# Transformer block with banded dilated attention, spatial gating and gated feed-forward

A Trainium2 kernel in Tile, and a series of changes to it. Each change is traced through the code, then its result is given.

The kernel takes 2048 tokens in four chunks of 512, normalises each chunk and projects it through `w_in` into queries, keys and values that go to DRAM scratch, and a gating pair. Matrix operands are split into `F32R` hi and lo tiles, and each projection weight passes through `wtile`: a DMA into `w_raw`, a ScalarE copy into `hi`, a VectorE subtraction into `lo`, then matmuls over four PSUM banks in `group`. Attention runs per half sequence `x` and per head: `scores` fills `S` tiles and a running maximum `macc`, and `mix` turns them into weighted values while `scores` of the next head is advanced between its steps. `out_proj`, `ffn_up` and `ffn_down` finish each chunk, the first and last through `out_rows`, which normalises rows and adds the residual. Semaphores are generated from the tile accesses, and the slots of each tag limit how far one stage may run ahead of another.

## The inputs

The reference program's inputs, by name, type and shape:

~~~text
x: float32 [1, 2048, 1024]
positions: int32 [1, 2048]
pre_mix_norm: float32 [1, 1024]
w_in: float32 [1, 1024, 2560]
sgu_ln_gain: float32 [1, 512]
sgu_ln_bias: float32 [1, 512]
sgu_w_spatial: float32 [1, 8, 128, 128]
sgu_b_spatial: float32 [1, 8, 128]
attn_out_norm: float32 [1, 512]
sgu_out_norm: float32 [1, 512]
w_out: float32 [1, 1024, 1024]
post_mix_norm: float32 [1, 1024]
pre_ffn_norm: float32 [1, 1024]
w_gate: float32 [1, 1024, 2816]
w_up: float32 [1, 1024, 2816]
w_down: float32 [1, 2816, 1024]
post_ffn_norm: float32 [1, 1024]
~~~

## The kernel

This version passes the check below. Parts that the changes do not touch are left out, as marked.

~~~python
from contextlib import ExitStack
from itertools import islice
import numpy as np
import concourse.bass as bass
import concourse.tile as tile
from concourse import mybir
from concourse.masks import make_identity
F32 = mybir.dt.float32
F32R = mybir.dt.float32r
I32 = mybir.dt.int32
AF = mybir.ActivationFunctionType
ALU = mybir.AluOpType
PSUM = bass.MemoryType.PSUM
DRAM = bass.MemoryType.DRAM
P = 128
SEQ = 2048
DM = 1024
NM = 4
TB = 512
NH = 8
HD = 64
DFF = 2816
NFF = DFF // P
KT = DM // P
NEG = -1.0e30
RMS_EPS = 1e-6
LN_EPS = 1e-5
PI = float(np.float32(3.1415925))
def _two_pi_parts(bits, n):
    rest, parts = 2.0 * np.pi, []
    for _ in range(n):
        e = np.floor(np.log2(rest))
        q = 2.0 ** (e - bits + 1)
        part = np.floor(rest / q) * q
        parts.append(float(part))
        rest -= part
    return parts + [float(np.float32(rest))]
def shape_constants():
    i = np.arange(P)
    d = i[None, :] - i[:, None]
    ln2 = 8.0 * np.log(2.0)
    def logmul(dl):
        m = ((dl >= 0) & (dl <= 128)).astype(int) + ((dl >= 0) & (dl % 4 == 0)).astype(int)
        return np.where(m == 0, NEG, np.where(m == 1, 0.0, ln2))
    m0, m1, m2 = (logmul(d + 128 * k) for k in range(3))
    q = np.arange(256)
    r, nq, ii = q // 64, (q // 32) % 2, q % 32
    dt = nq[None, :] * 128 + 4 * ii[None, :] + r[None, :] - i[:, None]
    p1 = np.where((dt >= 0) & (dt <= 128), 0.0, NEG)
    tril = (i[None, :] <= i[:, None]).astype(np.float64)
    freq = np.float32(500000.0) ** (-np.arange(0, 16, 2, dtype=np.float32) / np.float32(16))
    fcol = np.repeat(freq, 16)[:, None]
    return np.ascontiguousarray(
        np.concatenate([m2, m2, m1, m2, m0, m0, m1, p1, tril, fcol], axis=1).astype(np.float32))
W_RAW = 4
HP_W = 1000
HP_E = 1000
HP_Q = 200
HP_O = 100
HP_P = -20
LATE_TAIL = 4
WARM = 24
W_KEPT = 10
SU_AT = 1
XR = 2
PV_LAG = 1
GATE_LAG = 1
PV_BUF = 3
R1 = 1.2
R2 = 1.1
W_SPL = 4
# ... lines 72 to 74 left out
C_TRIL = 1152
C_FREQ = 1280
C_W = 1281
class Body:
    def __init__(self, tc, ctx, t):
        self.tc, self.nc, self.ctx, self.t = tc, tc.nc, ctx, t
        self.const = ctx.enter_context(tc.tile_pool(name="const", bufs=1))
        self.dram = ctx.enter_context(tc.tile_pool(name="scr", bufs=1, space=DRAM))
        self.psd = ctx.enter_context(tc.tile_pool(name="psd", bufs=4, space=PSUM))
        self.psq = ctx.enter_context(tc.tile_pool(name="psq", bufs=2, space=PSUM))
        self.psv = ctx.enter_context(tc.tile_pool(name="psv", bufs=2, space=PSUM))
        self.wp = ctx.enter_context(tc.tile_pool(name="wp", bufs=1))
        self.tiny = ctx.enter_context(tc.tile_pool(name="tiny", bufs=1))
        d = self.dram
        self.kT = [[d.tile([512, TB], F32, name=f"kT{m}_{s}") for s in range(2)] for m in range(NM)]
        self.qT = [[d.tile([512, TB], F32, name=f"qT{m}_{s}") for s in range(2)] for m in range(NM)]
        self.vD = [d.tile([NH, TB, P], F32, name=f"vD{m}") for m in range(NM)]
        self.wc = [[[d.tile([P, 512], F32, name=f"wc{c}_{k}_{s}") for s in range(2)] for k in range(KT)]
                   for c in range(5)]
        self.seen = [False] * 5
        self.h = [None] * NM
        self.su = {}
        self.r0 = [None] * NM
        self.r1 = [None] * NM
        self.fD = [d.tile([NFF, P, TB], F32, name=f"fD{m}") for m in range(NM)]
        self.aT = [d.tile([4, P, TB], F32, name=f"aT{m}") for m in range(NM)]
        self.sT = [d.tile([4, P, TB], F32, name=f"sT{m}") for m in range(NM)]
        self.x1 = [d.tile([TB, DM], F32, name=f"x1_{m}") for m in range(NM)]
        self.hD = d.tile([KT, 2, P, TB], F32, name="hD")
        self.rA = [d.tile([2 * TB], F32, name=f"rA{x}") for x in range(2)]
    def dma(self, out, in_):
        if out.dtype == F32R:
            out = out.bitcast(F32)
        if in_.dtype == F32R:
            in_ = in_.bitcast(F32)
        self.nc.sync.dma_start(out, in_)
    def rstd(self, ss, n, inv_n, eps, name, parts=P):
        v = self.nc.vector
        a = self.tiny.tile([parts, n], F32, name=name + "_a", tag="rs_a", bufs=3, padded_shape=[P, 32])
        y = self.tiny.tile([parts, n], F32, name=name + "_y", tag="rs_y", bufs=6, padded_shape=[P, 32])
        w = self.tiny.tile([parts, n], F32, name=name + "_w", tag="rs_w", bufs=3, padded_shape=[P, 32])
        v.tensor_scalar(a, ss, inv_n, eps, ALU.mult, ALU.add)
        v.tensor_scalar(y.bitcast(I32), a.bitcast(I32), 1, None, ALU.logical_shift_right)
        v.tensor_scalar(y.bitcast(I32), y.bitcast(I32), -1, 0x5F3759DF, ALU.mult, ALU.add)
        for _ in range(3):
            v.scalar_tensor_tensor(w, y, -0.5, y, ALU.mult, ALU.mult)
            v.tensor_tensor(w, w, a, ALU.mult)
            v.scalar_tensor_tensor(y, w, 1.5, y, ALU.add, ALU.mult)
        return y
    def wtile(self, src, perm=False, shape=None, save=None, pool=None, bufs=None):
        nc = self.nc
        pool, bufs = (pool, bufs) if pool else (self.wp, W_SPL)
        raw = self.wp.tile([P, 512], F32, name="w_raw", tag="w_raw", bufs=W_RAW)
        hi = pool.tile([P, 512], F32R, name="w_hi", tag="w_hi", bufs=bufs)
        lo = pool.tile([P, 512], F32R, name="w_lo", tag="w_lo", bufs=bufs)
        dst = raw if shape is None else raw.rearrange("p (a b) -> p a b", a=shape)
        self.dma(dst, src)
        if perm:
            rv = raw.rearrange("p (h a d) -> p a h d", h=8, a=8)
            hv = hi.rearrange("p (a h d) -> p a h d", h=8, a=8)
            lv = lo.rearrange("p (a h d) -> p a h d", h=8, a=8)
        else:
            rv, hv, lv = raw, hi, lo
        with self.tc.high_priority(HP_W):
            nc.scalar.copy(hv, rv)
            nc.vector.tensor_tensor(lv, rv, hv.bitcast(F32), ALU.subtract)
        if save is not None:
            self.dma(save[0], hi)
            self.dma(save[1], lo)
        return hi, lo
    def wcached(self, saved):
        nc = self.nc
        hi = self.wp.tile([P, 512], F32R, name="w_hi", tag="w_hi", bufs=W_SPL)
        lo = self.wp.tile([P, 512], F32R, name="w_lo", tag="w_lo", bufs=W_SPL)
        self.dma(hi, saved[0])
        self.dma(lo, saved[1])
        return hi, lo
    def group(self, nk, load, mms, evac, tail=2):
        nc = self.nc
        banks = [self.psd.tile([P, 512], F32, name="d", tag="d") for _ in range(4)]
        def emit(k, w, b):
            ops = mms(k, w, b)
            for j, (lhsT, rhs) in enumerate(ops):
                nc.tensor.matmul(banks[b], lhsT, rhs, start=(k == 0 and j == 0),
                                 stop=(k == nk - 1 and j == len(ops) - 1))
        for k in range(nk - tail):
# ... lines 161 to 171 left out
    def setup(self, pool):
        nc = self.nc
        c = self.const
        self.ident = c.tile([P, P], F32, name="ident")
        make_identity(nc, self.ident)
        self.su_pool = pool
    def setup_gains(self):
        nc, t, c, pool = self.nc, self.t, self.const, self.su_pool
        self.gT = c.tile([P, 40], F32, name="gT")
        gl = pool.tile([40, P], F32, name="gl")
        for off, name, n in ((0, "pre_mix_norm", 8), (8, "attn_out_norm", 4), (12, "sgu_out_norm", 4),
                             (16, "pre_ffn_norm", 8)):
            self.dma(gl[off:off + n], t[name].rearrange("o (k p) -> (o k) p", p=P))
        self.dma(gl[24:32], t["sgu_b_spatial"][0])
        ps = self.psq.tile([P, 512], F32, name="qk", tag="qk")
        nc.tensor.transpose(ps[:, 0:32], gl[0:32], self.ident[0:32, 0:32])
        nc.scalar.copy(self.gT[:, 0:32], ps[:, 0:32])
    def consts(self, pool):
        self.cst = self.const.tile([P, C_TRIL], F32, name="cst")
        self.cs0 = pool.tile([P, C_W - C_TRIL], F32, name="cs0")
        self.dma(self.cs0, self.t["consts"][:, C_TRIL:C_W])
    def trig(self, pool):
        nc, t, v = self.nc, self.t, self.nc.vector
        pi = pool.tile([P, P], I32, name="pos_i")
        for i in range(8):
            self.dma(pi[16 * i:16 * i + 16], t["positions"].rearrange("o (g t) -> (o g) t", t=P))
        a = pool.tile([P, P], F32, name="ang")
        k = pool.tile([P, P], F32, name="ang_k")
# ... lines 200 to 202 left out
        for scale, nparts in ((2048.0, 4), (1.0, 3)):
            v.tensor_scalar(k, a, float(1.0 / (2 * np.pi * scale)), magic, ALU.mult, ALU.add)
            v.tensor_scalar(k, k, -magic, None, ALU.add)
            for part in _two_pi_parts(7, nparts):
                v.scalar_tensor_tensor(a, k, -part * scale, a, ALU.mult, ALU.add)
        v.tensor_scalar(a, a, PI, -PI, ALU.min, ALU.max)
        nc.scalar.activation(k, a, AF.Abs)
        v.tensor_scalar(k, k, -1.0, float(np.pi / 2), ALU.mult, ALU.add)
        s = pool.tile([P, P], F32, name="sin_t")
        c = pool.tile([P, P], F32, name="cos_t")
        nc.scalar.activation(s, a, AF.Sin)
        nc.scalar.activation(c, k, AF.Sin)
        self.cosD = self.dram.tile([8, SEQ], F32, name="cosD")
        self.sinD = self.dram.tile([8, SEQ], F32, name="sinD")
        for src, dst in ((s, self.sinD), (c, self.cosD)):
            self.dma(dst.rearrange("i (g t) -> (i g) t", t=P), src)
    def spatial(self, pool):
        nc = self.nc
        w = pool.tile([P, 8, P], F32, name="wsp")
# ... lines 222 to 224 left out
        wsh = pool.tile([P, 8, P], F32R, name="wsh")
        wsl = pool.tile([P, 8, P], F32R, name="wsl")
        for half in range(2):
            ps = self.psq.tile([P, 512], F32, name="qk", tag="qk")
            for g in range(4):
                nc.tensor.transpose(ps[:, g * P:(g + 1) * P], w[:, 4 * half + g, :], self.ident)
            h = wsh[:, 4 * half:4 * half + 4, :].rearrange("p g i -> p (g i)")
            lo = wsl[:, 4 * half:4 * half + 4, :].rearrange("p g i -> p (g i)")
            nc.scalar.copy(h, ps)
            nc.vector.tensor_tensor(lo, ps, h.bitcast(F32), ALU.subtract)
        self.wsD = self.dram.tile([P, 2, 8, P], F32, name="wsD")
        self.dma(self.wsD[:, 0], wsh)
        self.dma(self.wsD[:, 1], wsl)
    def prep(self, src, pool, tag, gcol, hi, lo, r=None, first=False):
        nc = self.nc
        def load(n):
            xs[n] = pool.tile([P, 4, 512], F32, name="xs", tag=tag[0], bufs=tag[1])
            for j in range(4):
                self.dma(xs[n][:, j, :], src[j * P:(j + 1) * P, 512 * n:512 * n + 512])
                yield
        xs = [None, None]
        if r is None:
            ss = self.tiny.tile([P, 2, 4], F32, name="ss", tag="ss", bufs=4)
# ... lines 248 to 255 left out
            if first:
                ps = self.psq.tile([P, 512], F32, name="qk", tag="qk")
                for i in range(WARM):
                    nc.tensor.transpose(ps[:, (i % 4) * P:(i % 4 + 1) * P], xs[1][:, i % 4, 0:P], self.ident)
            nc.vector.tensor_tensor(ss[:, 0, :], ss[:, 0, :], ss[:, 1, :], ALU.add)
            r = self.rstd(ss[:, 0, :], 4, 1.0 / DM, RMS_EPS, "nr")
        for n in range(2):
# ... lines 263 to 266 left out
            for kt in range(4 * n, 4 * n + 4):
                ps = self.psq.tile([P, 512], F32, name="qk", tag="qk")
                c = (kt % 4) * P
                for j in range(4):
                    nc.tensor.transpose(ps[:, j * P:(j + 1) * P], xs[n][:, j, c:c + P], self.ident)
                g = self.gT[:, gcol + kt:gcol + kt + 1]
                nc.scalar.activation(hi[kt], ps, AF.Copy, scale=g)
                nc.vector.scalar_tensor_tensor(lo[kt], ps, g, hi[kt].bitcast(F32), ALU.mult, ALU.subtract)
                yield
    def stats(self, m, pool):
        nc = self.nc
        ss = self.tiny.tile([P, 2, 4], F32, name="ss", tag="ss", bufs=4)
        for n in range(2):
            for j in range(4):
                xr = pool.tile([P, 512], F32, name="xst", tag="xst", bufs=2)
# ... lines 282 to 286 left out
        self.r0[m] = self.tiny.tile([P, 4], F32, name="r0", tag="r0", bufs=2)
        nc.vector.tensor_copy(self.r0[m], r)
    def ip_load(self, c):
        first, self.seen[c] = not self.seen[c], True
        if not first:
            return lambda k: self.wcached(self.wc[c][k])
        w_in = self.t["w_in"][0].rearrange("(k p) c -> k p c", p=P)
        return lambda k: self.wtile(w_in[k, :, c * 512:(c + 1) * 512], save=self.wc[c][k])
    def ip_load2(self, c, pool):
        self.seen[c] = True
        w_in = self.t["w_in"][0].rearrange("(k p) c -> k p c", p=P)
        kept = {}
        def load(k):
            kept[k] = self.wtile(w_in[k, :, c * 512:(c + 1) * 512], perm=c < 2, pool=pool, bufs=W_KEPT)
            return kept[k]
        def again(k):
            for i in range(2):
                self.dma(self.wc[c][k][i], kept[k][i])
            return kept.pop(k)
        return load, again
    def ip_tiles(self, m, pool):
        self.h[m] = [[pool.tile([P, TB], F32R, name=n, tag=n, bufs=KT) for _ in range(KT)] for n in ("hh", "hl")]
        return self.h[m]
    def ip_start(self, m, pool, first=False):
        hh, hl = self.ip_tiles(m, pool)
        yield from self.prep(self.t["x"][0, m * TB:(m + 1) * TB], self.ip, ("big", 4), 0, hh, hl, self.r0[m], first)
    def ip_keep(self, m):
        for k in range(KT):
            for i in range(2):
                self.dma(self.hD[k, i], self.h[m][i][k])
                yield
        self.dma(self.cst, self.t["consts"][:, 0:C_TRIL])
    def ip_again(self, m):
        h = self.ip_tiles(m, self.ip)
        for k in range(KT):
            for i in range(2):
                self.dma(h[i][k], self.hD[k, i])
            yield
    def tok(self, m):
        hh, hl = self.h[m]
        def mms(k, w, b):
            s = slice(b * P, (b + 1) * P)
            return ((hh[k][:, s], w[0]), (hh[k][:, s], w[1]), (hl[k][:, s], w[0]))
        return mms
    def feat(self, m):
        hh, hl = self.h[m]
        def mms(k, w, b):
            s = slice(b * P, (b + 1) * P)
            return ((w[0][:, s], hh[k]), (w[0][:, s], hl[k]), (w[1][:, s], hh[k]))
        return mms
    def rotary(self, m, pool, tabs, n=1):
        rows = slice(m * TB, (m + 1) * TB)
        cs = pool.tile([P, TB], F32, name="cs", tag="cs", bufs=n)
        sn = pool.tile([P, TB], F32, name="sn", tag="sn", bufs=n)
        for half in range(2):
            for dst, src in ((cs, self.cosD), (sn, self.sinD)):
                self.dma(dst[64 * half:64 * half + 64], src[:, rows].unsqueeze(0).broadcast_to([8, 8, TB]))
        tabs[m] = cs, sn
    def ip_kq(self, m, sec, load, tabs):
        nc, pool, v = self.nc, self.ip, self.nc.vector
        scr = (self.qT, self.kT)[sec][m]
        def evac(b, ps):
            cs, sn = tabs[m]
            oh = pool.tile([P, TB], F32R, name="io", tag="io", bufs=4)
            ol = pool.tile([P, TB], F32R, name="io", tag="io", bufs=4)
            if sec == 0:
                ohv, olv, src = self.s4(oh), self.s4(ol), self.i4(ps)
            else:
                ohv, olv, src = oh, ol, ps
            if b == 0:
                u = pool.tile([P, TB], F32, name="rot", tag="io", bufs=4)
                w = pool.tile([P, TB], F32, name="rot", tag="io", bufs=4)
                v.scalar_tensor_tensor(u[0:64], ps[64:128], -1.0, sn[64:128], ALU.mult, ALU.mult)
                v.tensor_tensor(u[64:128], ps[0:64], sn[0:64], ALU.mult)
                v.tensor_tensor(w, ps, cs, ALU.mult)
                v.tensor_tensor(w, w, u, ALU.add)
                src = self.i4(w) if sec == 0 else w
            nc.scalar.copy(ohv, src)
            v.tensor_tensor(olv, src, ohv.bitcast(F32), ALU.subtract)
            self.dma(scr[0][b * P:(b + 1) * P, :], oh)
            self.dma(scr[1][b * P:(b + 1) * P, :], ol)
        yield from self.group(KT, load, self.feat(m), evac)
    def ip_v(self, m, load):
        nc, pool, v = self.nc, self.ip, self.nc.vector
        def evac(b, ps):
            pv = ps.rearrange("p (h e d) -> p h e d", h=4, e=2)
            for e in range(2):
                vo = pool.tile([P, 4, 2, HD], F32R, name="io", tag="io", bufs=4)
                nc.scalar.copy(vo[:, :, e, :], pv[:, :, e, :])
                v.tensor_tensor(vo[:, :, 1 - e, :], pv[:, :, e, :], vo[:, :, e, :].bitcast(F32), ALU.subtract)
                self.dma(self.vD[m][e::2, b * P:(b + 1) * P, :].rearrange("h p d -> p h d"),
                         vo.rearrange("p h s d -> p h (s d)"))
        yield from self.group(KT, load, self.tok(m), evac)
    def ip_qkv(self, m):
        tabs = {}
        self.rotary(m, self.ip, tabs)
        yield from self.ip_kq(m, 1, self.ip_load(1), tabs)
        yield from self.ip_kq(m, 0, self.ip_load(0), tabs)
        yield from self.ip_v(m, self.ip_load(2))
    def ip_su(self, m):
        nc, pool, v = self.nc, self.ip, self.nc.vector
        lng = pool.tile([P, 512], F32, name="lng", tag="cs", bufs=1)
        lnb = pool.tile([P, 512], F32, name="lnb", tag="sn", bufs=1)
# ... lines 390 to 393 left out
        st = self.tiny.tile([P, 4, 3], F32, name="st", tag="st", bufs=2)
        def evac_s(b, ps):
            vs[b] = pool.tile([P, 512], F32, name="vs", tag="io", bufs=4)
# ... lines 397 to 402 left out
            vh, vl = (pool.tile([P, 4, 512], F32R, name=n, tag="big", bufs=4) for n in ("vh", "vl"))
# ... lines 404 to 410 left out
        def evac_u(b, ps):
            if b == 0:
                part["ug"] = pool.tile([P, 4, 512], F32, name="ug", tag="big", bufs=4)
            nc.scalar.activation(part["ug"][:, b, :], ps, AF.Gelu)
        yield from self.group(KT, self.ip_load(3), self.tok(m), evac_u)
    def ip_gate(self, m):
# ... lines 417 to 419 left out
        ws = pool.tile([P, 2, 8, P], F32R, name="ws", tag="big", bufs=4)
# ... lines 421 to 423 left out
        for g2 in range(4):
            ps = self.psq.tile([P, 512], F32, name="qk", tag="qk")
            for gg in range(2):
                g = 2 * g2 + gg
                o = ps[:, gg * 256:(gg + 1) * 256]
                c = slice(g * 64, (g + 1) * 64)
                nc.tensor.matmul(o, ws[:, 0, g, :], vh[:, :, c], start=True, stop=False)
                nc.tensor.matmul(o, ws[:, 0, g, :], vl[:, :, c], start=False, stop=False)
                nc.tensor.matmul(o, ws[:, 1, g, :], vh[:, :, c], start=False, stop=True)
            for gg in range(2):
                g = 2 * g2 + gg
# ... lines 435 to 438 left out
        ss = self.tiny.tile([P, 4], F32, name="ssg", tag="ssg", bufs=2)
# ... lines 440 to 446 left out
        for ft in range(4):
            ps = self.psq.tile([P, 512], F32, name="qk", tag="qk")
            for j in range(4):
                nc.tensor.transpose(ps[:, j * P:(j + 1) * P], ug[:, j, ft * P:(ft + 1) * P], self.ident)
            o = pool.tile([P, TB], F32, name="io", tag="io", bufs=4)
            nc.scalar.activation(o, ps, AF.Copy, scale=self.gT[:, 12 + ft:13 + ft])
            self.dma(self.sT[m][ft], o)
            yield
    @staticmethod
    def s4(ap):
        return ap.rearrange("p (r i) -> p i r", r=4)
    @staticmethod
    def i4(ap):
        return ap.rearrange("p (i r) -> p i r", r=4)
    def attn_pools(self, pool):
        self.ap = pool
    def stacks(self, x, h):
        nc, pool = self.nc, self.ap
        nkm = 2 * (x + 1)
        def rows(scr):
            return scr.rearrange("(a h d) t -> h a d t", a=8, h=8)[h]
        qs = pool.tile([P, 4, 2, P], F32R, name="qs", tag="qs", bufs=1)
        ql = pool.tile([64, 4, 2, P], F32R, name="ql", tag="ql", bufs=1)
        ks = [pool.tile([P, TB], F32R, name="ks", tag="ks", bufs=4) for _ in range(nkm)]
        for mm in range(2):
            q = self.qT[2 * x + mm]
            for dst, src in ((qs[0:64], q[0]), (qs[64:128], q[0]), (ql, q[1])):
                self.dma(dst[:, :, mm, :], rows(src))
        for m in range(nkm):
            for s in range(2):
                self.dma(ks[m][64 * s:64 * s + 64, :], rows(self.kT[m][s]))
        return ks, qs, ql
    def values(self, x, h):
        pool = self.ap
        nkm = 2 * (x + 1)
        v4 = [pool.tile([P, 4, P], F32R, name="v4", tag="v4", bufs=4) for _ in range(nkm)]
        n0 = 0 if x == 0 else 7
        v1t = pool.tile([P, 8 * (x + 1) - n0, P], F32R, name="v1", tag="v1", bufs=1, padded_shape=[P, 9, P])
        v1 = {n: v1t[:, n - n0, :] for n in range(n0, 8 * (x + 1))}
        for m in range(nkm):
            self.dma(v4[m].rearrange("p r d -> p (r d)"), self.vD[m][h].rearrange("(i r) d -> i (r d)", r=4))
            lo = max(n0, 4 * m)
            cnt = 4 * m + 4 - lo
            if cnt > 0:
                self.dma(v1t[:, lo - n0:lo - n0 + cnt, :],
                         self.vD[m][h].rearrange("(j p) d -> p j d", p=P)[:, 4 - cnt:4])
        return v4, v1
    def lanes(self, acc, op, name):
        nc, v = self.nc, self.nc.vector
        red = self.tiny.tile([P, 32], F32, name=name + "_r", tag="ln_r", bufs=2)
        oth = self.tiny.tile([P, 32], F32, name=name + "_o", tag="ln_o", bufs=2)
        tr = self.ap.tile([P, 1024], F32, name=name + "_t", tag="mt", bufs=1)
        v.transpose(tr, acc)
        v.tensor_reduce(red, tr.rearrange("p (b j) -> p b j", j=32), mybir.AxisListType.X, op)
        for n in (64, 32):
            v.tensor_copy(oth[0:n], red[n:2 * n])
            v.tensor_tensor(red[0:n], red[0:n], oth[0:n], op)
        return red
    def to_row(self, src, dst, name):
        t = self.tiny.tile([32, 32], F32, name=name + "_w", tag="ln_w", bufs=2)
        self.nc.vector.transpose(t, src)
        self.dma(dst.rearrange("(b a) -> b a", a=32), t)
    @staticmethod
    def qview(u, a):
        if u[1][0] == "s":
            o = u[1][1] * 256 + u[1][2] * 128
            return a[:, o:o + u[2]]
        return a.rearrange("p (r c) -> p r c", r=4)[:, :, 32 * u[1][1]:32 * u[1][2]]
    @staticmethod
    def uview(u, a, off):
        s = a[:, off:off + u[2]]
        return s if u[1][0] == "s" else s.rearrange("p (r c) -> p r c", r=4)
    @staticmethod
    def twins(us):
        return len(us) == 2 and us[0][2] == us[1][2] == 256
# ... lines 522 to 534 left out
            off += u[2]
    def scores(self, x, h, st):
        nc, v, pool = self.nc, self.nc.vector, self.ap
        ks, qs, ql = self.stacks(x, h)
        yield
        qf, qlf = (t.rearrange("p r m i -> p (r m i)") for t in (qs, ql))
        q3, ql3 = (t.rearrange("p r m i -> p r (m i)") for t in (qs, ql))
        n0 = 8 * x
        tiles = []
        def keys4(r, m):
            return lambda lo, hi: ks[m][lo:hi, r::4]
        def keys1(n):
            return lambda lo, hi: ks[n // 4][lo:hi, (n % 4) * P:(n % 4) * P + P]
        for r in range(4):
            for pr in range(x + 1):
                us = []
# ... lines 551 to 553 left out
                tiles.append((us, C_S4B if pr == x else C_S4A))
        p1 = []
        for n in range(max(0, n0 - 1), n0 + 8):
            kq = n - n0
            lo, hi = max(kq, 0), min(kq + 2, 8)
            p1.append((keys1(n), ("p", lo, hi), 128 * (hi - lo), n, lo - kq))
        if x == 1:
            p1 = [p1[0], p1[8]] + p1[1:8]
        i = 0
        while i < len(p1):
            us, w = [], 0
            while i < len(p1) and w + p1[i][2] <= 512:
                us.append(p1[i])
                w += p1[i][2]
                i += 1
            tiles.append((us, None))
        def wide(us, u):
            return len(us) == 2 and us[0][2] == 256 and u[2] == 128
        macc = pool.tile([P, 1024], F32, name="macc", tag="acc", bufs=2)
        S = []
        seen = set()
        for us, cm in tiles:
            ps = self.psq.tile([P, 512], F32, name="qk", tag="qk")
            first = 128 if us[0][2] == 128 and cm is not None else 0
            off = first
            with self.tc.high_priority(HP_Q):
                for u in us:
                    o = self.uview(u, ps, off)
                    if u[1][0] == "p":
                        n0 = u[1][1]
                        if wide(us, u):
                            o, n0 = ps[:, off:off + 256].rearrange("p (r c) -> p r c", r=4), n0 - 1
                        qh, ql_ = (f[:, :, 32 * n0:32 * u[1][2]] for f in (q3, ql3))
                    else:
                        c = u[1][1] * 256 + u[1][2] * 128
                        if u[2] == 128:
                            o, c = ps[:, 0:256], c - 128
                        qh, ql_ = qf[:, c:c + 256], qlf[:, c:c + 256]
                    nc.tensor.matmul(o, u[0](0, P), qh, start=True, stop=False)
                    nc.tensor.matmul(o, u[0](0, 64), ql_, start=False, stop=True)
                    off += u[2]
            s = pool.tile([P, 512], F32, name="S", tag="S", bufs=self.sbufs)
            S.append(s)
# ... lines 597 to 603 left out
            else:
                o2 = 0
                for u in us:
# ... lines 607 to 610 left out
                    o2 += u[2]
            self.fold(us, s, macc, ALU.max, seen)
            if len(S) == len(tiles):
                st[h] = tiles, S, macc
            yield
    def mix(self, x, h, st, pair):
# ... lines 617 to 619 left out
        mb = pool.tile([P, 1024], F32, name="mb", tag="mt", bufs=1)
        red = self.lanes(macc, ALU.max, "mx")
        for c in range(1, 4):
            v.tensor_copy(red[32 * c:32 * c + 32], red[0:32])
        v.transpose(mb.rearrange("p (b j) -> p b j", j=32), red.unsqueeze(2).broadcast_to([P, 32, 32]))
        dacc = pool.tile([P, 1024], F32, name="dacc", tag="acc", bufs=2)
        yield
        A, B = (slice(0, 64), slice(64, 128)) if h % 2 == 0 else (slice(64, 128), slice(0, 64))
        a1 = pool.tile([P, 1024], F32, name="a1", tag="a1", bufs=1)
        if h % 2 == 0:
            pair["at"] = pool.tile([P, 1024], F32, name="at", tag="at", bufs=1)
            pair["un"] = pool.tile([P, 1024], F32, name="un2", tag="un2", bufs=1)
            pair["rb"] = pool.tile([P, 1024], F32, name="rb", tag="rb", bufs=1)
        at, un2, rb = pair["at"], pair["un"], pair["rb"]
        seen = set()
        cnt = 0
        for phase in range(2):
            sel = [(us, s) for (us, cm), s in zip(tiles, S) if (cm is None) == (phase == 1)]
            banks = [self.psv.tile([P, 512], F32, name="pv", tag="pv") for _ in range(2)]
# ... lines 639 to 646 left out
            last = {b: len(outs) - 1 - outs[::-1].index(b) for b in (0, 1)}
            cnt = 0
            todo = []
            def pv(us, ph, pl, phase=phase, banks=banks, first=first, last=last):
                nonlocal cnt
                off = 0
                for u in us:
                    vv = v4[u[3][0]][:, u[3][1], :] if phase == 0 else v1[u[3]]
                    if phase == 0:
                        b = u[1][1] // 2
                        c = (u[1][1] % 2) * 256
                        parts = [(b, banks[b][:, c:c + 256], lambda a, off=off: a[:, off:off + 256])]
                    else:
                        parts = []
                        for b in (0, 1):
                            lo, hi = max(u[1][1], 4 * b), min(u[1][2], 4 * b + 4)
                            if hi <= lo:
                                continue
                            ov = banks[b].rearrange("p (r c) -> p r c", r=4)[:, :, 32 * (lo - 4 * b):32 * (hi - 4 * b)]
                            parts.append((b, ov, lambda a, off=off, u=u, lo=lo, hi=hi:
                                          self.uview(u, a, off)[:, :, 32 * (lo - u[1][1]):32 * (hi - u[1][1])]))
                    for b, ov, sl in parts:
                        with self.tc.high_priority(HP_P):
                            nc.tensor.matmul(ov, vv, sl(ph), start=(cnt == first[b]), stop=False,
                                             skip_group_check=True)
                            nc.tensor.matmul(ov, vv, sl(pl), start=False, stop=(cnt == last[b]),
                                             skip_group_check=True)
                        cnt += 1
                    off += 256 if phase == 0 else u[2]
            for us, s in sel:
# ... lines 677 to 685 left out
                ph = pool.tile([P, 512], F32R, name="ph", tag="ph", bufs=PV_BUF)
                pl = pool.tile([P, 512], F32R, name="pl", tag="pl", bufs=PV_BUF)
# ... lines 688 to 716 left out
        dd = self.dram.tile([1024], F32, name=f"dd{x}_{h}")
# ... lines 718 to 732 left out
    def attn_norm(self, x):
        red = self.lanes(self.ssq[x], ALU.add, "an")
        r = self.rstd(red[0:32], 32, 1.0 / 512, RMS_EPS, "an", parts=32)
        self.to_row(r, self.rA[x], "an")
        yield
    def ff_pools(self, pool, fpool):
        self.fp = pool
        self.fpool = fpool
    def out_rows(self, m, n_k, load, ops, res, gain, dst, keep, late=False):
        nc, v, pool = self.nc, self.nc.vector, self.fp
        y = [pool.tile([P, 4, 512], F32, name="y", tag="y", bufs=2) for _ in range(2)]
        ss = self.tiny.tile([P, 2, 4], F32, name="ssy", tag="ssy", bufs=3)
        grow = []
        for n in range(2):
            g = pool.tile([P, 512], F32, name="grow", tag="grow", bufs=1)
            self.dma(g, self.t[gain][0, 512 * n:512 * n + 512].partition_broadcast(P))
            grow.append(g)
        if keep:
            sk = self.tiny.tile([P, 2, 4], F32, name="ssk", tag="ssk", bufs=3)
        xs = {}
        todo = [(n, j) for j in range(4) for n in range(2)] if late else [(n, j) for n in range(2) for j in range(4)]
        def fetch(i):
            if i < 8:
                n, j = todo[i]
                tag, bufs = ("ah", KT) if late else ("xr", XR)
                xs[i] = pool.tile([P, 512], F32, name="xr", tag=tag, bufs=bufs)
                self.dma(xs[i], res[j * P:(j + 1) * P, 512 * n:512 * n + 512])
        def row(i, r):
            n, j = todo[i]
            yj = y[n][:, j, :]
            v.scalar_tensor_tensor(yj, yj, r, xs[i], ALU.mult, ALU.add)
            self.dma(dst[j * P:(j + 1) * P, 512 * n:512 * n + 512], yj)
            if keep:
                nc.scalar.activation(self.junk, yj, AF.Square, accum_out=sk[:, n, j:j + 1])
            if not late:
                fetch(i + XR)
# ... lines 769 to 771 left out
        for n in range(2):
            def evac(b, ps, n=n):
                nc.scalar.activation(self.junk, ps, AF.Square, accum_out=ss[:, n, b:b + 1])
                v.tensor_tensor(y[n][:, b, :], ps, grow[n], ALU.mult)
                if late and n == 1:
                    v.tensor_tensor(ss[:, 0, b:b + 1], ss[:, 0, b:b + 1], ss[:, 1, b:b + 1], ALU.add)
                    r = self.rstd(ss[:, 0, b:b + 1], 1, 1.0 / DM, RMS_EPS, "po")
                    row(2 * b, r)
                    row(2 * b + 1, r)
            yield from self.group(n_k, lambda k, n=n: load(k, n), ops, evac, tail=LATE_TAIL if late and n == 1 else 2)
        if not late:
            for i in range(XR):
                fetch(i)
            v.tensor_tensor(ss[:, 0, :], ss[:, 0, :], ss[:, 1, :], ALU.add)
# ... lines 786 to 788 left out
        if keep:
            v.tensor_tensor(sk[:, 0, :], sk[:, 0, :], sk[:, 1, :], ALU.add)
            r1 = self.rstd(sk[:, 0, :], 4, 1.0 / DM, RMS_EPS, "pk")
            self.r1[m] = self.tiny.tile([P, 4], F32, name="r1", tag="r1", bufs=NM)
            v.tensor_copy(self.r1[m], r1)
        yield
    def ffn_mid(self, m, nxt):
        if nxt is None:
            yield from self.ffn_down(m)
        else:
            yield from _merge(self.ffn_down(m), 49, self.ffn_prep(nxt), 12)
    def out_proj(self, m):
        nc, t, v, pool = self.nc, self.t, self.nc.vector, self.fp
        ah = [pool.tile([P, TB], F32R, name="ah", tag="ah", bufs=KT) for _ in range(KT)]
        al = [pool.tile([P, TB], F32R, name="al", tag="al", bufs=KT) for _ in range(KT)]
        rb = pool.tile([P, TB], F32, name="rbw", tag="tmp", bufs=4)
        order = [4, 5, 6, 7, 0, 1, 2, 3]
        with self.tc.high_priority(HP_O):
            for kt in order:
                raw = pool.tile([P, TB], F32, name="araw", tag="tmp", bufs=4)
# ... lines 809 to 821 left out
        def ops(k, w, b):
            s = slice(b * P, (b + 1) * P)
            k = order[k]
            return ((ah[k][:, s], w[0]), (ah[k][:, s], w[1]), (al[k][:, s], w[0]))
        rows = slice(m * TB, (m + 1) * TB)
        yield from self.out_rows(m, KT, lambda k, n: self.wtile(w_out[order[k], :, 512 * n:512 * n + 512]), ops,
                                 t["x"][0, rows], "post_mix_norm", self.x1[m], True)
    def ffn_prep(self, m):
        pool = self.fp
        ah = [pool.tile([P, TB], F32R, name="ah", tag="ah", bufs=KT) for _ in range(KT)]
        al = [pool.tile([P, TB], F32R, name="al", tag="al", bufs=KT) for _ in range(KT)]
        self.act = ah, al
        yield from self.prep(self.x1[m], pool, ("xs", 1), 16, ah, al, self.r1[m])
    def ffn_up(self, m):
# ... lines 836 to 840 left out
        for g in range(NFF // 2):
            cols = slice(256 * g, 256 * g + 256)
            def load(k):
                ks = slice(2 * k, 2 * k + 2)
                return (self.wtile(wg[:, ks, cols], shape=2), self.wtile(wu[:, ks, cols], shape=2))
            def feat(k, w, b):
                wh, wl = w[b // 2]
                out = []
                for kk in range(2):
                    s = slice(256 * kk + 128 * (b % 2), 256 * kk + 128 * (b % 2) + 128)
                    kt = 2 * k + kk
                    out += [(wh[:, s], ah[kt]), (wh[:, s], al[kt]), (wl[:, s], ah[kt])]
                return out
            hold = {}
            def evac(b, ps, g=g, hold=hold):
                if b < 2:
                    s = pool.tile([P, TB], F32, name="sil", tag="tmp", bufs=4)
# ... lines 858 to 868 left out
    def fsplit(self, ff, s, pool, nb):
        fh, fl = self.f
        fh[ff] = pool.tile([P, TB], F32R, name="fh", tag="fh", bufs=nb)
        fl[ff] = pool.tile([P, TB], F32R, name="fl", tag="fl", bufs=nb)
        self.nc.scalar.copy(fh[ff], s)
        self.nc.vector.tensor_tensor(fl[ff], s, fh[ff].bitcast(F32), ALU.subtract)
    def ffn_down(self, m):
# ... lines 876 to 879 left out
        def load_d(k, n):
            if spill:
                s = pool.tile([P, TB], F32, name="araw", tag="tmp", bufs=4)
                self.dma(s, self.fD[m][k])
                self.fsplit(k, s, pool, 2)
            return self.wtile(wd[k, :, 512 * n:512 * n + 512]) + (fh[k], fl[k])
        def ops(k, w, b):
            s = slice(b * P, (b + 1) * P)
            return ((w[2][:, s], w[0]), (w[2][:, s], w[1]), (w[3][:, s], w[0]))
        rows = slice(m * TB, (m + 1) * TB)
        yield from self.out_rows(m, NFF, load_d, ops, self.x1[m], "post_ffn_norm", t["out"][0, rows], False,
                                 m == NM - 1)
def _merge(a, na, b, nb):
# ... lines 893 to 908 left out
def drain(*gens):
    for g in gens:
        for _ in g:
            pass
def chain(*gens):
    for g in gens:
        yield from g
def call(f, *a):
    f(*a)
    yield
def merge(a, na, b, nb):
    drain(_merge(a, na, b, nb))
def build(tc, t):
    with ExitStack() as ctx:
        b = Body(tc, ctx, t)
        b.junk = b.const.tile([P, 512], mybir.dt.bfloat16, name="junk")
        ipx = ExitStack()
        ip = ipx.enter_context(tc.tile_pool(name="ip", bufs=1, side="left"))
        b.ip = ip
        with tc.tile_pool(name="sp", bufs=1, side="right") as sp:
            with tc.tile_pool(name="su", bufs=1) as su:
                b.setup(su)
                drain(b.ip_start(0, sp, True))
                b.consts(sp)
                b.trig(su)
# ... lines 934 to 940 left out
            with tc.tile_pool(name="su2", bufs=1) as su:
# ... lines 942 to 946 left out
        atx = ExitStack()
        at = atx.enter_context(tc.tile_pool(name="at", bufs=1, side="right"))
        b.attn_pools(at)
        b.sbufs = 12
        ssq = at.tile([P, 1024], F32, name="ssq")
        b.ssq = [ssq, ssq]
        def heads(x):
            st, pair = {}, {}
            yield from b.scores(x, 0, st)
            for h in range(NH):
                ahead = b.scores(x, h + 1, st) if h + 1 < NH else iter(())
                for step in b.mix(x, h, st, pair):
                    yield
                    if step:
                        next(ahead, None)
                        yield
                for _ in ahead:
                    yield
            yield from b.attn_norm(x)
        G = 8 + 2 * GATE_LAG
# ... lines 967 to 974 left out
        ff = ffx.enter_context(tc.tile_pool(name="ff", bufs=1, side="left"))
# ... lines 976 to 979 left out
        ff2 = ctx.enter_context(tc.tile_pool(name="ff2", bufs=1, side="right"))
# ... lines 981 to 984 left out
_INS = ["x", "positions", "pre_mix_norm", "w_in", "sgu_ln_gain", "sgu_ln_bias", "sgu_w_spatial", "sgu_b_spatial",
        "attn_out_norm", "sgu_out_norm", "w_out", "post_mix_norm", "pre_ffn_norm", "w_gate", "w_up", "w_down",
        "post_ffn_norm"]
def kernel(**inputs):
    import concourse.bacc as _bacc
    from concourse.bass_utils import run_bass_kernel_spmd as _run
    nc = _bacc.Bacc("TRN2", target_bir_lowering=False, num_devices=1)
    arrays, args = {}, {}
    for name in _INS:
        a = np.ascontiguousarray(inputs[name])
        arrays[f"in_{name}"] = a
        args[name] = nc.dram_tensor(f"in_{name}", a.shape, mybir.dt.from_np(a.dtype), kind="ExternalInput").ap()
    c = shape_constants()
    arrays["consts"] = c
    args["consts"] = nc.dram_tensor("consts", c.shape, F32, kind="ExternalInput").ap()
    args["out"] = nc.dram_tensor("out", (1, SEQ, DM), F32, kind="ExternalOutput").ap()
# ... lines 1001 to 1005 left out
~~~

## The check

Each version is built for the chip and then run in the instruction-level simulator with its race detector on. The run must end, and the outputs must be finite and agree with the reference within bounds. A version can fail by a data race (a PSUM bank conflict among them), a semaphore race, a deadlock, NaN or inf, wrong values, a read of memory that it has not written, or a refusal by the build. The simulator fills memory that was never written with NaN and refuses most reads of bytes that still belong to an earlier tile. Tile gives a tile its slot at its first write; tiles of one tag take their slots in the order in which the code first writes them, while other ready work may be reordered; a deadlock over slots is found when the kernel is built.

## Change 1, to the kernel above

~~~diff
--- before.py
+++ after.py
@@ -47,12 +47,13 @@
     r, nq, ii = q // 64, (q // 32) % 2, q % 32
     dt = nq[None, :] * 128 + 4 * ii[None, :] + r[None, :] - i[:, None]
     p1 = np.where((dt >= 0) & (dt <= 128), 0.0, NEG)
+    p1 = p1.reshape(32, 4, 256).transpose(1, 0, 2).reshape(P, 256)
     tril = (i[None, :] <= i[:, None]).astype(np.float64)
     freq = np.float32(500000.0) ** (-np.arange(0, 16, 2, dtype=np.float32) / np.float32(16))
     fcol = np.repeat(freq, 16)[:, None]
     return np.ascontiguousarray(
         np.concatenate([m2, m2, m1, m2, m0, m0, m1, p1, tril, fcol], axis=1).astype(np.float32))
-W_RAW = 4
+W_RAW = 3
 HP_W = 1000
 HP_E = 1000
 HP_Q = 200
@@ -62,7 +63,7 @@
 WARM = 24
 W_KEPT = 10
 SU_AT = 1
-XR = 2
+XR = 1
 PV_LAG = 1
 GATE_LAG = 1
 PV_BUF = 3
@@ -110,9 +111,9 @@
         self.nc.sync.dma_start(out, in_)
     def rstd(self, ss, n, inv_n, eps, name, parts=P):
         v = self.nc.vector
-        a = self.tiny.tile([parts, n], F32, name=name + "_a", tag="rs_a", bufs=3, padded_shape=[P, 32])
+        a = self.tiny.tile([parts, n], F32, name=name + "_a", tag="rs_a", bufs=2, padded_shape=[P, 32])
         y = self.tiny.tile([parts, n], F32, name=name + "_y", tag="rs_y", bufs=6, padded_shape=[P, 32])
-        w = self.tiny.tile([parts, n], F32, name=name + "_w", tag="rs_w", bufs=3, padded_shape=[P, 32])
+        w = self.tiny.tile([parts, n], F32, name=name + "_w", tag="rs_w", bufs=2, padded_shape=[P, 32])
         v.tensor_scalar(a, ss, inv_n, eps, ALU.mult, ALU.add)
         v.tensor_scalar(y.bitcast(I32), a.bitcast(I32), 1, None, ALU.logical_shift_right)
         v.tensor_scalar(y.bitcast(I32), y.bitcast(I32), -1, 0x5F3759DF, ALU.mult, ALU.add)
@@ -349,10 +350,7 @@
             cs, sn = tabs[m]
             oh = pool.tile([P, TB], F32R, name="io", tag="io", bufs=4)
             ol = pool.tile([P, TB], F32R, name="io", tag="io", bufs=4)
-            if sec == 0:
-                ohv, olv, src = self.s4(oh), self.s4(ol), self.i4(ps)
-            else:
-                ohv, olv, src = oh, ol, ps
+            ohv, olv, src = self.s4(oh), self.s4(ol), self.i4(ps)
             if b == 0:
                 u = pool.tile([P, TB], F32, name="rot", tag="io", bufs=4)
                 w = pool.tile([P, TB], F32, name="rot", tag="io", bufs=4)
@@ -360,7 +358,7 @@
                 v.tensor_tensor(u[64:128], ps[0:64], sn[0:64], ALU.mult)
                 v.tensor_tensor(w, ps, cs, ALU.mult)
                 v.tensor_tensor(w, w, u, ALU.add)
-                src = self.i4(w) if sec == 0 else w
+                src = self.i4(w)
             nc.scalar.copy(ohv, src)
             v.tensor_tensor(olv, src, ohv.bitcast(F32), ALU.subtract)
             self.dma(scr[0][b * P:(b + 1) * P, :], oh)
@@ -466,16 +464,23 @@
         def rows(scr):
             return scr.rearrange("(a h d) t -> h a d t", a=8, h=8)[h]
         qs = pool.tile([P, 4, 2, P], F32R, name="qs", tag="qs", bufs=1)
-        ql = pool.tile([64, 4, 2, P], F32R, name="ql", tag="ql", bufs=1)
+        ql = pool.tile([P, 4, 2, P], F32R, name="ql", tag="ql", bufs=1)
         ks = [pool.tile([P, TB], F32R, name="ks", tag="ks", bufs=4) for _ in range(nkm)]
         for mm in range(2):
             q = self.qT[2 * x + mm]
-            for dst, src in ((qs[0:64], q[0]), (qs[64:128], q[0]), (ql, q[1])):
+            for dst, src in ((qs[0:64], q[0]), (qs[64:128], q[0]), (ql[0:64], q[1]), (ql[64:128], q[1])):
                 self.dma(dst[:, :, mm, :], rows(src))
         for m in range(nkm):
             for s in range(2):
                 self.dma(ks[m][64 * s:64 * s + 64, :], rows(self.kT[m][s]))
-        return ks, qs, ql
+        nf = 7 * x
+        k1 = pool.tile([P, 8 + x, P], F32R, name="k1", tag="k1", bufs=1, padded_shape=[P, 9, P])
+        for m in range(nf // 4, nkm):
+            lo = max(nf, 4 * m)
+            n = 4 * m + 4 - lo
+            nc.gpsimd.tensor_copy(k1[:, lo - nf:lo - nf + n, :].rearrange("p j (r i) -> p j r i", r=4),
+                                  ks[m].rearrange("p (r j i) -> p j r i", r=4, j=4)[:, 4 - n:4])
+        return ks, k1, nf, qs, ql
     def values(self, x, h):
         pool = self.ap
         nkm = 2 * (x + 1)
@@ -488,8 +493,9 @@
             lo = max(n0, 4 * m)
             cnt = 4 * m + 4 - lo
             if cnt > 0:
-                self.dma(v1t[:, lo - n0:lo - n0 + cnt, :],
-                         self.vD[m][h].rearrange("(j p) d -> p j d", p=P)[:, 4 - cnt:4])
+                src = self.vD[m][h].rearrange("(j i r) d -> r i j d", r=4, i=32)
+                for r in range(4):
+                    self.dma(v1t[32 * r:32 * r + 32, lo - n0:lo - n0 + cnt, :], src[r, :, 4 - cnt:4])
         return v4, v1
     def lanes(self, acc, op, name):
         nc, v = self.nc, self.nc.vector
@@ -535,16 +541,16 @@
             off += u[2]
     def scores(self, x, h, st):
         nc, v, pool = self.nc, self.nc.vector, self.ap
-        ks, qs, ql = self.stacks(x, h)
+        ks, k1, nf, qs, ql = self.stacks(x, h)
         yield
         qf, qlf = (t.rearrange("p r m i -> p (r m i)") for t in (qs, ql))
         q3, ql3 = (t.rearrange("p r m i -> p r (m i)") for t in (qs, ql))
         n0 = 8 * x
         tiles = []
         def keys4(r, m):
-            return lambda lo, hi: ks[m][lo:hi, r::4]
+            return ks[m][:, r * P:(r + 1) * P]
         def keys1(n):
-            return lambda lo, hi: ks[n // 4][lo:hi, (n % 4) * P:(n % 4) * P + P]
+            return k1[:, n - nf, :]
         for r in range(4):
             for pr in range(x + 1):
                 us = []
@@ -589,8 +595,8 @@
                         if u[2] == 128:
                             o, c = ps[:, 0:256], c - 128
                         qh, ql_ = qf[:, c:c + 256], qlf[:, c:c + 256]
-                    nc.tensor.matmul(o, u[0](0, P), qh, start=True, stop=False)
-                    nc.tensor.matmul(o, u[0](0, 64), ql_, start=False, stop=True)
+                    nc.tensor.matmul(o, u[0], qh, start=True, stop=False)
+                    nc.tensor.matmul(o, u[0], ql_, start=False, stop=True)
                     off += u[2]
             s = pool.tile([P, 512], F32, name="S", tag="S", bufs=self.sbufs)
             S.append(s)
~~~

The change stores keys residue-major, copies them into a new `k1` tile, reorders `p1` and `v1t` rows, widens `ql` to 128 partitions, and lowers `W_RAW`, `XR`, `rs_a` and `rs_w`. Two things are to be checked: whether `k1`, `v1t` and `p1` list each block's 128 keys in one common order, and whether every tile in a reduced or single slot is last read before its successor's first write.

`s4(oh)` filled from `i4(ps)`, or from `i4(w)` for `b == 0`, puts token 4i + r of a chunk in column 128r + i. So `keys4` has token 4k + r on partition k, as `v4` does. The `k1` copy moves column 128r + 32j + i, which is token 128j + 4i + r, to column 32r + i of block j. `v1t` puts that token on partition 32r + i, and row 32r + i of `p1` is old row 4i + r. At x = 1 `nf` is 7, and blocks 7 to 15 fill nine entries. One order serves all three.

`heads` exhausts `ahead` before the next `stacks`, so a head's matmuls on `k1`, `qs` and `ql` all stand before the next writes, and both halves of `ql` are written. A `w_raw` tile ends at the `lo` subtraction, which, beyond its own load and copy, can wait only for `hi` and `lo` slots that earlier matmuls and stores free. `row(i)` reads `xs[i]` before it calls `fetch(i + XR)`. `rs_a` and `rs_w` stay inside `rstd`, which returns `y`. Each of these last reads needs nothing from its successor.

Verdict: it passes the check.

Result: the version passed the check.

## Change 2, on top of change 1

~~~diff
--- before.py
+++ after.py
@@ -953,7 +953,7 @@
         atx = ExitStack()
         at = atx.enter_context(tc.tile_pool(name="at", bufs=1, side="right"))
         b.attn_pools(at)
-        b.sbufs = 12
+        b.sbufs = 10
         ssq = at.tile([P, 1024], F32, name="ssq")
         b.ssq = [ssq, ssq]
         def heads(x):
~~~

The change lowers `b.sbufs`, the number of slots of tag `S` in the attention pool, from 12 to 10. Two things are to be checked: whether ten slots hold every `S` tile that `scores` writes for one head at x = 1 before `mix` can release any, and whether the `S` tiles of head h + 1 get slots as `mix` of head h finishes with its own.

At x = 1 the loops over four `r` and two `pr` append 8 tiles. `p1` lists n = 7 to 15, two entries of width 128 and seven of 256. Reordered, they pack as 128 + 128 + 256 and three pairs of 256, which makes 4 more. Each of the 12 tiles takes its own `S`, and `st[h] = tiles, S, macc` comes only with the twelfth. `mix` first reduces `macc` through `self.lanes(macc, ALU.max, "mx")` into `mb`, and consumes the tiles later, in `for us, s in sel:`. Ten slots cannot hold twelve tiles.

The circle closes on the first head at x = 1. The eleventh `S` waits for a slot. A slot waits for `mix` to consume one of the first ten. That waits for `mb`, `mb` for the finished `macc`, and `macc` for the fold of the eleventh `S`. The two `qk` slots stay with the eleventh and twelfth products, so later scores stop too.

The second place is never reached here, because this `mix` releases nothing. At x = 0 there are 4 + 4 = 8 tiles, which fit.

Verdict: it deadlocks.

Result: the version deadlocked.

~~~text
DeadlockException: Deadlock detected!
Tile S_7164 (needed by I-7165, InstTensorTensor from kernel.py::608) is waiting for a slot of tag 'S' (without tag= or offset=, a tile's tag is its name) of pool 'at' (bufs=10); all of that tag's slots are held by S_6881, S_6907, S_6934, S_6960, S_7007, S_7023, S_7040, S_7056, S_7107, S_7137.
Tile qk_7506 (needed by I-7507, InstMatmult from kernel.py::598) is waiting for a slot of tag 'qk' (without tag= or offset=, a tile's tag is its name) of pool 'psq' (bufs=2); all of that tag's slots are held by qk_7159, qk_7186.
Tile v4_8201 (needed by I-8206, InstDMACopy from kernel.py::111) is waiting for a slot of tag 'v4' (without tag= or offset=, a tile's tag is its name) of pool 'at' (bufs=4); all of that tag's slots are held by v4_7233, v4_7234, v4_7235, v4_7236.
[cut]
~~~

## Change 3, on top of change 1

~~~diff
--- before.py
+++ after.py
@@ -350,7 +350,10 @@
             cs, sn = tabs[m]
             oh = pool.tile([P, TB], F32R, name="io", tag="io", bufs=4)
             ol = pool.tile([P, TB], F32R, name="io", tag="io", bufs=4)
-            ohv, olv, src = self.s4(oh), self.s4(ol), self.i4(ps)
+            if sec == 0:
+                ohv, olv, src = self.s4(oh), self.s4(ol), self.i4(ps)
+            else:
+                ohv, olv, src = oh, ol, ps
             if b == 0:
                 u = pool.tile([P, TB], F32, name="rot", tag="io", bufs=4)
                 w = pool.tile([P, TB], F32, name="rot", tag="io", bufs=4)
~~~

The change makes `evac` in `ip_kq` use the plain views of `oh`, `ol` and `ps` when `sec` is 1, leaving `src = self.i4(w)` for `b == 0` as it is. Two things are to be checked: whether key columns reach `kT` in the order that `keys4` and the `k1` copy assume, and whether `ohv`, `olv` and `src` agree in shape and element order for `b == 0`.

With `sec` 1 the new branch sets `ohv, olv, src = oh, ol, ps`, so for b = 1 to 3 column c of `kT` is token c of its chunk. The readers in the version it starts from expect token 4i + r in column 128r + i. `keys4(1, m)` takes columns 128 to 255, so its partition 0 holds token 128. `v4[:, 1, :]` has token 1 on partition 0, and the mask row is token 1's as well. The `k1` copy goes wrong likewise: column 32 of block 0 is read from column 128, so it holds token 128 where `v1t` and `p1` have token 1.

For `b == 0`, `ohv` is [P, 512] and `src` is `self.i4(w)`, [P, 128, 4]. The view `"p (i r) -> p i r"` only nests the free axis, so both sides run over 512 consecutive elements in one order. The shapes differ but the order agrees, and this slice also stores token order.

All four slices therefore break the layout that the readers assume. Scores of one key weigh the value of another, under that other key's mask, and the output is wrong.

Verdict: it gives wrong values.

Result: the version gave wrong values.

~~~text
output 0 (1, 2048, 1024): relative error 6.351e-01 (under 2e-2 is asked for); farthest at (0, 1452, 618): -3.0535659790039062 for 2.7372121810913086
~~~

## Change 4, to the kernel above

~~~diff
--- before.py
+++ after.py
@@ -62,7 +62,7 @@
 WARM = 24
 W_KEPT = 10
 SU_AT = 1
-XR = 2
+XR = 1
 PV_LAG = 1
 GATE_LAG = 1
 PV_BUF = 3
@@ -110,9 +110,9 @@
         self.nc.sync.dma_start(out, in_)
     def rstd(self, ss, n, inv_n, eps, name, parts=P):
         v = self.nc.vector
-        a = self.tiny.tile([parts, n], F32, name=name + "_a", tag="rs_a", bufs=3, padded_shape=[P, 32])
+        a = self.tiny.tile([parts, n], F32, name=name + "_a", tag="rs_a", bufs=2, padded_shape=[P, 32])
         y = self.tiny.tile([parts, n], F32, name=name + "_y", tag="rs_y", bufs=6, padded_shape=[P, 32])
-        w = self.tiny.tile([parts, n], F32, name=name + "_w", tag="rs_w", bufs=3, padded_shape=[P, 32])
+        w = self.tiny.tile([parts, n], F32, name=name + "_w", tag="rs_w", bufs=2, padded_shape=[P, 32])
         v.tensor_scalar(a, ss, inv_n, eps, ALU.mult, ALU.add)
         v.tensor_scalar(y.bitcast(I32), a.bitcast(I32), 1, None, ALU.logical_shift_right)
         v.tensor_scalar(y.bitcast(I32), y.bitcast(I32), -1, 0x5F3759DF, ALU.mult, ALU.add)
~~~

The change lowers `XR` from 2 to 1, and the slots of tags `rs_a` and `rs_w` in `rstd` from 3 to 2. Two things are to be checked: whether `row(i)` makes the last read of its `xr` tile before `fetch(i + XR)` first writes the next, and whether every `rs_a` and `rs_w` tile is last read inside the `rstd` call that writes it.

When `late` is false, `for i in range(XR):` now issues `fetch(0)` alone. `row(i, r)` reads `xs[i]` in `v.scalar_tensor_tensor(yj, yj, r, xs[i], ALU.mult, ALU.add)`, and `fetch(i + XR)`, which is `fetch(i + 1)`, stands at its end. The read needs `y`, filled by `evac`, and `r`, from `rstd`; neither depends on a later `xr` tile. The store and the square that follow read `yj`, not `xs[i]`. So the single slot is free for each fetch, and `if i < 8` ends the series. With `late` true the tag is `"ah"` and `row` fetches nothing, so `XR` plays no part there.

In `rstd`, `a` is written first, read by the shift, and read three times by `v.tensor_tensor(w, w, a, ALU.mult)`. `w` is last read by the third `v.scalar_tensor_tensor(y, w, 1.5, y, ALU.add, ALU.mult)`. Only `y` is returned, and its 6 slots are unchanged. Both tiles die inside their own call, on instructions that need only that call's tiles. A third call therefore takes slots that an earlier call frees, and no circle can form.

Verdict: it passes the check.

Result: the version passed the check.

## Change 5, to the kernel above

~~~diff
--- before.py
+++ after.py
@@ -52,7 +52,7 @@
     fcol = np.repeat(freq, 16)[:, None]
     return np.ascontiguousarray(
         np.concatenate([m2, m2, m1, m2, m0, m0, m1, p1, tril, fcol], axis=1).astype(np.float32))
-W_RAW = 4
+W_RAW = 3
 HP_W = 1000
 HP_E = 1000
 HP_Q = 200
~~~

The change lowers `W_RAW`, the number of slots of tag `w_raw` that `wtile` loads weights into, from 4 to 3. Two things are to be checked: whether the copy into `hi` and the subtraction into `lo` are the last readers of each `w_raw` tile, and whether paired `wtile` calls in `ffn_up` can always free a `w_raw` slot while `w_hi` and `w_lo` slots await matmuls.

`wtile` writes `raw` by `self.dma(dst, src)`, and `rv` is `raw` or a rearranged view of it. Two instructions read it: `nc.scalar.copy(hv, rv)` and `nc.vector.tensor_tensor(lv, rv, hv.bitcast(F32), ALU.subtract)`. The second also needs `hi`, so it comes last. The `save` DMAs and the matmuls take `hi` and `lo`, and `wcached` loads those two directly. No `w_raw` tile outlives its split.

In `ffn_up`, `load(k)` calls `wtile` twice, so a step needs two tiles each of `w_raw`, `w_hi` and `w_lo`, against 3, 4 and 4 slots. Number the tiles in code order. Raw tile t waits for the split of tile t - 3, and that split, once its load lands, can wait only for the `w_hi` and `w_lo` slots of tile t - 7. Those are freed by matmuls, and each matmul from `emit(k, w, b)` reads only weight tiles of its own k: tile t - 7 and its partner, t - 8 or t - 6, both split already. Every wait points to an earlier tile, so three slots only shorten the prefetch.

Verdict: it passes the check.

Result: the version passed the check.
